# A change to a kernel

A Trainium2 kernel in raw Bass. Each change is traced through the code before it is run; then its result is given, and at the end why.

## The inputs

From the reference program:

~~~python
D_MODEL = 1024
BATCH = 1
SEQ = 256
DEPTH = 1
GRID_W = 64
CTX_LEN = 256
DN_HEADS = 8
DN_HEAD_DIM = 128
DN_WIDTH = DN_HEADS * DN_HEAD_DIM
SHORT_CONV = 5
CHUNK = 64
POOL_GROUPS = 4
POOL_WINDOWS = (2, 4, 8, 16)
POOL_WIDTH = D_MODEL
POOL_GROUP_DIM = POOL_WIDTH // POOL_GROUPS
D_MIX = DN_WIDTH + POOL_WIDTH
PROJ_SIZES = (3 * DN_WIDTH, 4 * DN_HEADS, DN_WIDTH, POOL_WIDTH, POOL_WIDTH)
D_PROJ = sum(PROJ_SIZES)
PROJ_SPLITS = tuple(int(s) for s in np.cumsum(PROJ_SIZES)[:-1])
EPS = 1e-6
DEPTH_2 = 2
N_MIXERS = 2
N_A = (DEPTH_2 + 1) // 2
N_B = DEPTH_2 // 2
N_MOD = 9
D_FF = 2816
CONV_DIM = D_MODEL
CONV_W = 3
MLA_HEADS = 8
QK_NOPE = 128
QK_ROPE = 64
QK_HEAD = QK_NOPE + QK_ROPE
V_HEAD = 128
Q_LORA = 256
KV_LORA = 128
ROPE_BASE = 10000.0
QK_SCALE = QK_HEAD ** -0.5
Q_BLOCK = 128
_drawn_inputs = setup_inputs
def setup_inputs(seed=0):
    out = dict(first_inputs(seed))
    for name, value in second_inputs(seed + 1).items():
        if name != "x":
            out[name + "_2"] = value
    return out
def setup_inputs(seed=0):
    import zlib
    import numpy as np
    out = dict(_drawn_inputs(seed))
    spreads = {}
    factors = {'b_mod': 4.547,
     'ctx_2': 4.112,
     'mla_g_qa_2': 8.0,
     'mla_g_kva_2': 6.451,
     'mla_g_q_2': 8.0,
     'mla_g_k_2': 8.0}
    for name, (base, spread) in spreads.items():
        noise = np.random.default_rng([zlib.crc32(name.encode()), seed]).standard_normal(out[name].shape)
        drawn = base * np.exp(spread * noise) if base else spread * noise
        out[name] = __import__('jax').numpy.asarray(drawn.astype(out[name].dtype))
    for name, factor in factors.items():
        out[name] = (out[name] * factor).astype(out[name].dtype)
    return out
~~~

## The kernel

This version passes the check below. Parts that the changes do not touch are left out, as marked.

~~~python
from contextlib import ExitStack
import numpy as np
import concourse.bass as bass
from concourse import mybir
F32 = mybir.dt.float32
F32R = mybir.dt.float32r
ACT = mybir.ActivationFunctionType
ALU = mybir.AluOpType
AX_X = mybir.AxisListType.X
P = 128
D = 1024
KT = D // P
# ... lines 13 to 16 left out
FT = FF // P
HALF = FT // 2
# ... lines 19 to 23 left out
NOPE, ROPE = 128, 64
QK_HEAD = NOPE + ROPE
TILES_PER_CHUNK = 8
CHUNK = TILES_PER_CHUNK * P
RING = 3
# ... lines 29 to 32 left out
CH_OUT = CH_IN + N_IN
N_OUT = 16
N_FFN = 2 * (2 * HALF + HALF * KT // TILES_PER_CHUNK)
CH_FFN = [CH_OUT + N_OUT, 0, 0, 0]
CH_SC = CH_FFN[0] + N_FFN
N_SC = 32
CH_FFN[1] = CH_SC + N_SC
CH_FFN[2] = CH_FFN[1] + N_FFN
CH_MLA = CH_FFN[2] + N_FFN
N_MLA = 17
CH_FFN[3] = CH_MLA + N_MLA
N_CHUNKS = CH_FFN[3] + N_FFN
AHEAD = 2
N_STREAM = N_CHUNKS + AHEAD + 1
# ... lines 47 to 57 left out
def late_plan():
    ups = [("up", h, f) for h in range(2) for f in range(HALF)]
    downs = [("down", h, d) for h in range(2) for d in range(KT)]
    first = [slot for slot in ups[0:8] for _ in range(2)]
    second = [ups[10]] * 2 + downs[0:8] + [slot for slot in ups[HALF:HALF + 3] for _ in range(2)]
    third = [slot for slot in ups[HALF + 5:2 * HALF] for _ in range(2)] + [downs[8]] * 2 + [downs[9]] * 2
    short = [ups[10]] * 2 + downs[0:6]
    slots, g = {}, LATE_GROUP0
    for n, plan in ((0, (first, second, third)), (1, (first, second, third)), (2, (first, short))):
# ... lines 67 to 130 left out
FFN_FIRST, SC_FIRST, IN_FIRST, OUT_FIRST, MLA_FIRST = 4, 6, 4, 6, 4
def mark_plan():
    stages = {}
    before = [0] * (N_CHUNKS + 1)
    groups_before = {}
    count = groups = 0
    def stage(name, first_chunk, sizes):
# ... lines 138 to 140 left out
        tile = first_chunk * TILES_PER_CHUNK
        for n in sizes:
            if n == MOVING_CHUNK:
                before[tile // TILES_PER_CHUNK] = count
                tile += TILES_PER_CHUNK
# ... lines 146 to 151 left out
            for j in range(turn.k):
                for _ in range(turn.groups):
                    if tile % TILES_PER_CHUNK == 0:
                        before[tile // TILES_PER_CHUNK] = count
                    tile += 1
                    if tile % TILES_PER_CHUNK == 0 or j == turn.k - 1:
# ... lines 158 to 165 left out
    for n in range(4):
        if n == 1:
            stage("sc", CH_SC, [Together(SC_FIRST, 8)] + [8] * (32 - SC_FIRST))
        if n == 3:
            stage("mla", CH_MLA, [Together(MLA_FIRST, 8)] + [2] * 12 + [1] * 8 + [MOVING_CHUNK] + [8] * 8)
        for half in range(2):
            stage(("ffn", n, half), CH_FFN[n] + half * N_FFN // 2,
                  [Together(FFN_FIRST, 8)] + [8] * (2 * HALF - FFN_FIRST) + [HALF] * KT)
    before[N_CHUNKS] = count
    return before, stages, groups_before
CHUNK_BEFORE, GROUP_DONE, GROUPS_BEFORE = mark_plan()
def two_block_kernel(nc, stream, modstream, tokens, ctx2, conds, cols_in, consts_in, rope_tab, count_in, out):
# ... lines 178 to 191 left out
    w_raw = sb("w_raw", [P, RING, CHUNK])
    w_hi = sb("w_hi", [P, RING, CHUNK], F32R)
    w_lo = sb("w_lo", [P, RING, CHUNK], F32R)
# ... lines 195 to 258 left out
    with Scope() as s:
# ... lines 260 to 262 left out
        with Scope() as s2:
            g_hi = s2("g_hi", [P, HALF, T], F32R)
            g_lo = s2("g_lo", [P, HALF, T], F32R)
# ... lines 266 to 290 left out
    raw_full = [sem(f"raw_full{i}") for i in range(RING)]
# ... lines 292 to 301 left out
    w_hi_ready = sem("w_hi_ready")
    w_lo_ready = sem("w_lo_ready")
# ... lines 304 to 346 left out
    def load_chunk(sp, i, slot):
        sp.dma_start(w_raw[:, slot, :], stream[i]).then_inc(raw_full[slot], 16)
    def mod_where(p):
        g, q = p // MOD_PARTS, p % MOD_PARTS
        return (g, q // 2, q % 2) if g < MOD_GROUPS - 1 else (g, q, 0)
    def mod_buffer(p):
        if p < MOD_EARLY:
            return mod_raw[:, p % 3, :], mod_full[p % 3], 16 * (p // 3 + 1)
        n, slot = divmod(p - MOD_EARLY, RECUR_RING)
        return mod_raw[:, slot, :], recur_full[slot], 16 * (n + 1)
    def load_mod(sp, p):
        g, k, half = mod_where(p)
        room, full, _ = mod_buffer(p)
        sp.dma_start(room, modstream[g * MOD_PARTS + 2 * k + half]).then_inc(full, 16)
    def load_late(sp, q):
        g, half, k = LATE_ORDER[q]
        if q >= LATE_RING:
            sp.wait_ge(late_used, q - LATE_RING + 1)
        sp.dma_start(late[:, q % LATE_RING, :], modstream[g * MOD_PARTS + 2 * k + half]).then_inc(late_full[q % LATE_RING], 16)
    def stream_loads(sp, first, last):
        while first < last and first % RING:
            sp.wait_ge(w_lo_ready, first - RING + 1)
            load_chunk(sp, first, first % RING)
            first += 1
        rounds = (last - first) // RING
        if rounds > 0:
            with sp.Fori(0, rounds) as r:
                for s_ in range(RING):
                    sp.wait_ge(w_lo_ready, r * RING + (first + s_ - RING + 1))
                    load_chunk(sp, r * RING + (first + s_), s_)
            first += rounds * RING
        while first < last:
            sp.wait_ge(w_lo_ready, first - RING + 1)
            load_chunk(sp, first, first % RING)
            first += 1
    IN_LOADS = N_IN + AHEAD + 1
    def sp_program(sp):
        sp.dma_start(cond[:], conds[:]).then_inc(cond_in, 16)
        for m in range(3):
            load_mod(sp, m)
        sp.dma_start(h[:], tokens[:]).then_inc(tokens_in, 16)
        sp.dma_start(cols[:], cols_in[:]).then_inc(const_in, 16)
        sp.dma_start(consts[:, 0:2, :], consts_in[:, 0:2, :]).then_inc(const_in, 16)
        for m in range(3, MOD_EARLY):
            sp.wait_ge(mod_used, m - 2)
            load_mod(sp, m)
        for i in range(RING):
            load_chunk(sp, i, i)
        sp.dma_start(consts[:, 2:, :], consts_in[:, 2:, :]).then_inc(masks_in, 16)
        sp.dma_start(inv_cnt[:], count_in[:]).then_inc(masks_in, 16)
        stream_loads(sp, RING, IN_LOADS)
        sp.wait_ge(normed, KT)
        sp.dma_start(h[:, :, L:T], ctx2[:]).then_inc(ctx2_in, 16)
        sp.wait_ge(mod_used, MOD_EARLY)
        for r in range(MOD_LATE - MOD_EARLY):
            if r >= RECUR_RING:
                sp.wait_ge(mod_used, MOD_EARLY + r - RECUR_RING + 1)
            load_mod(sp, MOD_EARLY + r)
            if r == 2:
                for i in range(IN_LOADS, IN_LOADS + RING):
                    sp.wait_ge(w_lo_ready, i - RING + 1)
                    load_chunk(sp, i, i % RING)
        sp.wait_ge(d_o, 8)
        at, q = IN_LOADS + RING, 0
        for n in range(3):
            for half in range(2):
                first = CH_FFN[n] + half * HALF_CHUNKS
                for place in [("up", f, 2 * f + 3) for f in range(HALF)] \
                        + [("down", d, 2 * HALF + HALF * d // TILES_PER_CHUNK + 3) for d in range(KT)]:
                    parts = LATE_SLOTS.get((n, place[0], half, place[1]), ())
                    if parts:
                        stream_loads(sp, at, first + place[2] + 1)
                        at = first + place[2] + 1
                    for _ in parts:
                        load_late(sp, q)
                        q += 1
        assert q == len(LATE_ORDER)
        stream_loads(sp, at, N_STREAM)
    def low_half(pool, i, slot):
        pool.wait_ge(w_hi_ready, i + 1)
# ... lines 427 to 444 stand in the diff
        nc.tensor.matmul(out_ap, wl, hi, start=start, stop=False)
        nc.tensor.matmul(out_ap, wh, hi, start=False, stop=False)
        if before_low is not None:
            before_low()
        return nc.tensor.matmul(out_ap, wh, lo, start=False, stop=stop)
    def linear(pe, key, sizes, first_chunk, rhs, width, group0=0, chunk_off=0, group_off=0,
               before=None, after=None):
        tile = first_chunk * TILES_PER_CHUNK
        first = group0
        for n in sizes:
            turn = n if isinstance(n, Together) else Together(1, n)
            for k in range(turn.k):
                for e in range(first, first + turn.groups):
                    g = GROUPS_BEFORE[key] + e
                    if k == 0 and g >= BANKS:
                        pe.wait_ge(groups_read, g - BANKS + 1 + group_off)
                    if tile % TILES_PER_CHUNK == 0:
                        pe.wait_ge(w_lo_ready, tile // TILES_PER_CHUNK + 1 + chunk_off)
                    before_low = before(e, k) if before is not None else None
                    hi, lo = rhs(e, k)
                    w = width(e) if callable(width) else width
                    last = product3(pe, bank[g % BANKS][:, 0:w], tile, hi, lo, k == 0, k == turn.k - 1,
                                    before_low)
                    tile += 1
                    if tile % TILES_PER_CHUNK == 0 or k == turn.k - 1:
                        last.then_inc(linear_done, 1)
            first += turn.groups
            if after is not None:
                for e in range(first - turn.groups, first):
                    after(e)
    def mod_part(pe, p):
        g, k, half = mod_where(p)
        room, full, count = mod_buffer(p)
        pe.wait_ge(full, count)
        if p % MOD_PARTS == 0 and g:
            pe.wait_ge(mod_copied, g)
        for jj in range(2):
            j = 2 * half + jj
            which = 0 if g * MOD_COLS + j * 512 < 3 * D else 1
            last = nc.tensor.matmul(bank[MOD_BANK][32 * j:32 * j + 32, :], cond[:, which, k, :],
                                    room[:, jj * 512:(jj + 1) * 512],
                                    start=(k == 0), stop=(k == KT - 1))
        last.then_inc(mod_used, 1)
    def mod_turn(pe, g, b=MISC_BANK):
        pe.wait_ge(mod_copied, g + 1)
        if g:
            pe.wait_ge(mod_ready, g)
        for t in range(4):
            last = nc.tensor.transpose(bank[b][:, t * P:(t + 1) * P], mod_row[:, t * P:(t + 1) * P],
                                       C(Const.IDENT))
        last.then_inc(mod_turned, 1)
    def late_sum(pe, g):
        pe.wait_ge(late_used, LATE_LAST[g])
        pe.wait_ge(mod_copied, g)
        for j in range(4 if g < MOD_GROUPS - 1 else 2):
            for c in range(2):
                last = nc.tensor.matmul(bank[MOD_BANK][32 * j:32 * j + 32, :], col(Cols.SEL + 7 - c, 32),
                                        late_acc[:, c, j, :], start=(c == 0), stop=(c == 1))
        last.then_inc(late_summed, 1)
    late_next = [0]
    def dve_late(dve, *slot):
        for g, half, k in LATE_SLOTS.get(slot, ()):
            q = late_next[0]
            late_next[0] += 1
            dve.wait_ge(late_full[q % LATE_RING], 16 * (q // LATE_RING + 1))
            if q:
                dve.wait_ge(late_used, q)
            if half == k == 0 and g > LATE_GROUP0:
                dve.wait_ge(late_summed, g - LATE_GROUP0)
            part = late[:, q % LATE_RING, :]
            for c in range(2):
                acc = late_acc[:, c, 2 * half:2 * half + 2, :].rearrange("p a b -> p (a b)")
                if k == 0:
                    last = nc.vector.tensor_scalar(acc, part, cond[:, 1, k, c:c + 1], None, ALU.mult)
                else:
                    last = nc.vector.scalar_tensor_tensor(acc, part, cond[:, 1, k, c:c + 1], acc, ALU.mult, ALU.add)
            last.then_inc(late_used, 1)
    def act_mod_copy(act, g):
        if g < LATE_GROUP0:
            act.wait_ge(mod_used, MOD_PARTS * (g + 1))
# ... lines 525 to 583 left out
    def dve_norm(dve, i, m, width):
# ... lines 585 to 587 left out
        def low(k):
            dve.wait_ge(norm_hi, KT * i + k + 1)
            shift = NORMS[i][1]
            for c, s_ in sides(width):
                last = nc.vector.scalar_tensor_tensor(n_lo[:, k, s_], nt[:, k % 2, s_],
                                                      mods[:, shift + k, c:c + 1],
                                                      n_hi[:, k, s_].bitcast(F32), ALU.add, ALU.subtract)
            last.then_inc(normed, 1)
        for k in range(KT):
            if k >= 2:
                dve.wait_ge(normed, KT * i + k - 1)
            for c, s_ in sides(width):
                last = nc.vector.scalar_tensor_tensor(nt[:, k % 2, s_], h[:, k, s_],
                                                      gains[:, i, k, c:c + 1], bank[MISC_BANK][:, s_],
# ... lines 602 to 613 left out
    def act_norm(act, i, m, width):
# ... lines 615 to 617 left out
        for k in range(KT):
            act.wait_ge(scaled, KT * i + k + 1)
            for c, s_ in sides(width):
                last = nc.scalar.activation(n_hi[:, k, s_], nt[:, k % 2, s_], ACT.Identity,
                                            bias=mods[:, shift + k, c:c + 1])
            last.then_inc(norm_hi, 1)
    def dve_square(dve, k, s_):
        if k == 0:
            step(nc.vector.tensor_tensor(sq_acc[:, s_], h[:, 0, s_], h[:, 0, s_], ALU.mult))
            return
        square = nc.vector.tensor_tensor(nt[:, k % 2, s_], h[:, k, s_], h[:, k, s_], ALU.mult)
# ... lines 629 to 632 left out
        ins = nc.vector.tensor_tensor(sq_acc[:, s_], sq_acc[:, s_], nt[:, k % 2, s_], ALU.add)
# ... lines 634 to 639 left out
    def split_ahead(act, i, chunk_off=0, mark_off=0, turn_off=0):
        c = i + AHEAD
        act.wait_ge(raw_full[c % RING], 16 * (c // RING + 1) + turn_off)
        if i >= 1:
            act.wait_ge(linear_done, CHUNK_BEFORE[i] + mark_off)
        nc.scalar.copy(w_hi[:, c % RING, :], w_raw[:, c % RING, :]).then_inc(w_hi_ready, 1)
# ... lines 646 to 720 left out
        before = pe_operands(pe, 0)
# ... lines 722 to 861 left out
    def dve_in(dve):
# ... lines 863 to 886 left out
        def u_low(ui):
            dve.wait_ge(u_hi_ready, ui + 1)
            nc.vector.tensor_tensor(u_lo[:, ui % 4, :], boxr[:, ui % 2].rearrange("p r c -> p (r c)"),
                                    u_hi[:, ui % 4, :].bitcast(F32), ALU.subtract).then_inc(u_lo_ready, 1)
# ... lines 891 to 904 left out
        for ui in range(8):
# ... lines 906 to 939 left out
            for r in range(ROWS):
                ins = nc.vector.scalar_tensor_tensor(r_[:, r], r_[:, r], 1.0 / counts[r], u[:, r, 8:8 + GRID_W],
                                                     ALU.mult, ALU.subtract)
# ... lines 943 to 959 left out
        for z in range(8):
# ... lines 961 to 974 left out
            if z == 6:
# ... lines 976 to 984 left out
                nc.vector.tensor_tensor(e_tail[:], tot[:], cum[:], ALU.subtract).then_inc(cum_ready, 1)
# ... lines 986 to 1004 left out
    MOD_SLOTS = {"first": 2, "last": 2}
# ... lines 1006 to 1039 left out
    def pe_recur(pe):
# ... lines 1041 to 1047 left out
        def four(fn, s_):
            for j in range(4):
                last = fn(j)
            last.then_inc(s_, 1)
# ... lines 1052 to 1128 left out
        def inverse(r):
# ... lines 1130 to 1137 left out
            some_mods(r, "first")
# ... lines 1139 to 1241 left out
    def act_recur(act):
# ... lines 1243 to 1269 left out
        for r, (step_, hg) in enumerate(ROUNDS):
# ... lines 1271 to 1273 left out
            mods_copied(r, "first")
# ... lines 1275 to 1372 left out
    def dve_recur(dve):
# ... lines 1374 to 1426 left out
        def state_sum(r, side):
# ... lines 1428 to 1435 left out
            for j in range(4):
                last = nc.vector.scalar_tensor_tensor(
                    st[:, j], st[:, j], e_tot[:, t, gc.start + j:gc.start + j + 1], b4(b0 + 2)[:, j],
                    ALU.mult, ALU.subtract)
# ... lines 1440 to 1449 left out
        for r, (step_, hg) in enumerate(ROUNDS):
# ... lines 1451 to 1458 left out
            turned_groups(r, "first")
# ... lines 1460 to 1478 left out
            for n, d, t, hs, b0, gc in batches:
                w = W[d]
                dve.wait_ge(p_rhs, n + 1)
                if step_:
                    dve.wait_ge(g_ks, n - 3)
                    for j in range(4):
                        last = nc.vector.scalar_tensor_tensor(
                            w["rhs"][:, j], b4(b0 + 2)[:, j], be_cum[:, t, gc.start + j:gc.start + j + 1],
                            w["rhs"][:, j], ALU.mult, ALU.subtract)
# ... lines 1488 to 1503 left out
            turned_groups(r, "last")
# ... lines 1505 to 1589 left out
    def dve_out(dve):
# ... lines 1591 to 1593 left out
        for i in range(4):
            dve.wait_ge(y_hi_ready, i + 1)
            nc.vector.tensor_tensor(y_pair(y_lo, i), y_pair(y_pool, i), y_pair(y_hi, i).bitcast(F32),
                                    ALU.subtract).then_inc(y_lo_ready, 1)
# ... lines 1598 to 1600 left out
        def out_low(i):
            dve.wait_ge(y_hi_ready, 5 + i)
            nc.vector.tensor_tensor(y_pair(y_lo, 4 + i), o_pairs[i], y_pair(y_hi, 4 + i).bitcast(F32),
                                    ALU.subtract).then_inc(y_lo_ready, 1)
# ... lines 1605 to 1634 left out
    HALF_CHUNKS, HALF_GROUPS = N_FFN // 2, 2 * HALF + KT
# ... lines 1636 to 1644 left out
    def halves(eng, n, body):
        if n == 3:
            with eng.Fori(0, 2) as half:
# ... lines 1648 to 1651 left out
    def pe_ffn(pe, n):
        i, m, _, hid0 = FFNS[n]
        w, key, first = ffn_width(n), ("ffn", n, 0), CH_FFN[n]
        pe_norm(pe, m, w, summed=n > 0)
        operands = pe_operands(pe, i)
        def body(half):
# ... lines 1658 to 1664 left out
            def before_up(g, k):
                late(g, k)
                return operands(g, k)
            def before_down(g, k):
                late(g, k)
                if g == 2 * HALF:
                    pe.wait_ge(hid_lo, half * HALF + (hid0 + k + 1))
            linear(pe, key, [Together(FFN_FIRST, KT)] + [KT] * (2 * HALF - FFN_FIRST), first,
                   lambda g, k: (n_hi[:, k, 0:w], n_lo[:, k, 0:w]), w,
                   chunk_off=half * HALF_CHUNKS, group_off=half * HALF_GROUPS, before=before_up)
            linear(pe, key, [HALF] * KT, first + 2 * HALF, lambda g, k: (g_hi[:, k, 0:w], g_lo[:, k, 0:w]), w,
                   group0=2 * HALF, chunk_off=half * HALF_CHUNKS, group_off=half * HALF_GROUPS, before=before_down)
        halves(pe, n, body)
    def finished(chunk, together):
        return [] if chunk < together - 1 else list(range(together)) if chunk == together - 1 else [chunk]
    def act_ffn(act, n):
        i, m, _, hid0 = FFNS[n]
        w, key = ffn_width(n), ("ffn", n, 0)
        g0 = GROUPS_BEFORE[key]
        act_norm(act, i, m, w)
        def late(half, g):
            if n < 3 and (n, half, g) in LATE_COPY:
                act_mod_copy(act, LATE_COPY[n, half, g])
        def body(half):
            def high(f):
                act.wait_ge(groups_read, half * HALF_GROUPS + (g0 + 2 * f + 2))
                nc.scalar.copy(g_hi[:, f, 0:w], prod[:, f % 2, 0:w]).then_inc(hid_hi, 1)
            for j in range(HALF_CHUNKS):
                for g in finished(j, FFN_FIRST):
                    f = g // 2
                    if g >= 2 * HALF or g % 2:
                        continue
                    act.wait_ge(linear_done, half * MARKS + GROUP_DONE[key][g])
                    late(half, g)
                    if f >= 2:
                        act.wait_ge(groups_read, half * HALF_GROUPS + (g0 + 2 * f - 2))
                    nc.scalar.activation(silu[:, f % 2, 0:w], bank[(g0 + g) % BANKS][:, 0:w],
                                         ACT.Silu).then_inc(gate_ready, 1)
                    if f:
                        high(f - 1)
                split_ahead(act, CH_FFN[n] + j + 1, mark_off=half * MARKS,
                            turn_off=half * (16 * HALF_CHUNKS // RING))
                if j == 2 * HALF - 1:
                    high(HALF - 1)
                if j >= 2 * HALF and (j - 2 * HALF) * TILES_PER_CHUNK % HALF < TILES_PER_CHUNK:
                    late(half, 2 * HALF + (j - 2 * HALF) * TILES_PER_CHUNK // HALF)
        halves(act, n, body)
    def dve_residual(dve, key, g_first, gate, w, d, mark_off=0, group_off=0, squares=True):
        g = GROUPS_BEFORE[key] + g_first + d
        dve.wait_ge(linear_done, mark_off + GROUP_DONE[key][g_first + d])
        for c, s_ in sides(w):
            last = nc.vector.scalar_tensor_tensor(h[:, d, s_], bank[g % BANKS][:, s_], gates[:, gate, d, c:c + 1],
                                                  h[:, d, s_], ALU.mult, ALU.add)
        last.then_inc(groups_read, 1)
        if squares:
            dve.wait_ge(groups_read, group_off + (g + 1))
            dve_square(dve, d, slice(0, w))
    def dve_ffn(dve, n):
        i, m, gate, hid0 = FFNS[n]
        w, key = ffn_width(n), ("ffn", n, 0)
        g0 = GROUPS_BEFORE[key]
        dve_norm(dve, i, m, w)
        squares = n < 3
        steps = SQUARE_STEPS if squares else 0
        def late(half, g, what, at):
            if n == 3:
                return
            if (n, half, g) in LATE_BIAS:
                dve_mod_bias(dve, LATE_BIAS[n, half, g])
                if LATE_LAST[LATE_BIAS[n, half, g]] == LATE_ENDS[n]:
                    dve.wait_ge(mod_ready, LATE_BIAS[n, half, g] + 1)
                    for which in LATE_USES[n][0]:
                        step(dve_gain(dve, which))
                    for which in LATE_USES[n][1]:
                        step(dve_gate(dve, which))
            dve_late(dve, n, what, half, at)
        def body(half):
            if n == 3:
                dve_loop[0] = half * steps
            def low(f):
# ... lines 1745 to 1751 stand in the diff
                if f >= 2:
                    dve.wait_ge(hid_lo, half * HALF + (hid0 + f - 1))
                nc.vector.tensor_tensor(prod[:, f % 2, 0:w], silu[:, f % 2, 0:w], bank[g % BANKS][:, 0:w],
                                        ALU.mult).then_inc(groups_read, 2)
                if f:
                    low(f - 1)
# ... lines 1758 to 1763 stand in the diff
        halves(dve, n, body)
        dve_loop[0] = 0
        if n == 3:
            assert dve_count[0] - before == steps
            dve_count[0] += steps
    def pe_sc(pe):
        i, m, _, hid0 = SC
        pe_norm(pe, m, T)
        linear(pe, "sc", [Together(SC_FIRST, KT)] + [KT] * (24 - SC_FIRST), CH_SC,
               lambda g, k: (n_hi[:, k, :], n_lo[:, k, :]), T,
               before=pe_operands(pe, i))
        def before(g, k):
            if g == 24:
                pe.wait_ge(hid_lo, hid0 + k + 1)
        linear(pe, "sc", [KT] * KT, CH_SC + 24, lambda g, k: (g_hi[:, k, :], g_lo[:, k, :]), T, group0=24,
               before=before)
    def act_sc(act):
        i, m, _, hid0 = SC
        g0 = GROUPS_BEFORE["sc"]
        act_norm(act, i, m, T)
        def high(ct):
            act.wait_ge(groups_read, g0 + 3 * ct + 3)
            nc.scalar.copy(g_hi[:, ct, :], prod[:, ct % 2, :]).then_inc(hid_hi, 1)
        for j in range(N_SC):
            for g in finished(j, SC_FIRST):
                ct = g // 3
                if g >= 24 or g % 3:
                    continue
                act.wait_ge(linear_done, GROUP_DONE["sc"][g])
                if ct >= 2:
                    act.wait_ge(groups_read, g0 + 3 * ct - 4)
                nc.scalar.copy(silu[:, ct % 2, :], bank[(g0 + g) % BANKS][:]).then_inc(gate_ready, 1)
                if ct:
                    high(ct - 1)
            split_ahead(act, CH_SC + j + 1)
            if j == 23:
                high(KT - 1)
    def dve_sc(dve):
        i, m, gate, hid0 = SC
        g0 = GROUPS_BEFORE["sc"]
        dve_norm(dve, i, m, T)
        step(nc.vector.memset(sc_pad[:], 0.0))
        conv_view = sc_conv[:].rearrange("p (a t) -> p a t", a=2)
        def low(ct):
            dve.wait_ge(hid_hi, hid0 + ct + 1)
            nc.vector.tensor_tensor(g_lo[:, ct, :], prod[:, ct % 2, :], g_hi[:, ct, :].bitcast(F32),
                                    ALU.subtract).then_inc(hid_lo, 1)
        for ct in range(KT):
            dve.wait_ge(gate_ready, hid0 + ct + 1)
            dve.wait_ge(linear_done, GROUP_DONE["sc"][3 * ct + 1])
            nc.vector.tensor_tensor(sc_pad[:, ct % 2, :, 1:1 + L],
                                    silu[:, ct % 2, :].rearrange("p (a t) -> p a t", a=2),
                                    bank[(g0 + 3 * ct + 1) % BANKS][:].rearrange("p (a t) -> p a t", a=2),
                                    ALU.mult).then_inc(groups_read, 2)
            dve.wait_ge(groups_read, g0 + 3 * ct + 2)
            for tap in range(3):
                src, wt = sc_pad[:, ct % 2, :, tap:tap + L], col(Cols.SC_CONV + 3 * ct + tap)
                if tap == 0:
                    step(nc.vector.tensor_scalar(conv_view, src, wt, None, ALU.mult))
                else:
                    step(nc.vector.scalar_tensor_tensor(conv_view, src, wt, conv_view, ALU.mult, ALU.add))
            dve.wait_ge(linear_done, GROUP_DONE["sc"][3 * ct + 2])
            if ct >= 2:
                dve.wait_ge(hid_lo, hid0 + ct - 1)
            nc.vector.tensor_tensor(prod[:, ct % 2, :], sc_conv[:], bank[(g0 + 3 * ct + 2) % BANKS][:],
                                    ALU.mult).then_inc(groups_read, 1)
            if ct:
                low(ct - 1)
        low(KT - 1)
        for d in range(KT):
            dve_residual(dve, "sc", 24, gate, T, d)
    l_sq, l_summed, l_ms, l_rs, l_scaled, l_hi, l_lo = (
        sem(f"lora_{n}") for n in ("sq", "summed", "ms", "rs", "scaled", "hi", "lo"))
    h_sq, h_sq_used, h_summed, h_ms, h_rs, h_scaled = (
        sem(f"head_{n}") for n in ("sq", "sq_used", "summed", "ms", "rs", "scaled"))
    rope_t, rope_turned, rope_done = (sem(f"rope_{n}") for n in ("t", "turned", "done"))
    s_ready, s_max, s_exp, s_norm, s_turned, s_copied, s_out, s_out_hi, s_out_lo = (
        sem(f"att_{n}") for n in ("scores", "max", "exp", "norm", "turned", "copied", "out", "out_hi", "out_lo"))
    h_bc = sem("head_bc")
    q_raw = probs_t
# ... lines 1844 to 1850 left out
    def pe_mla(pe):
# ... lines 1852 to 1856 left out
        linear(pe, "mla", [Together(MLA_FIRST, KT)], CH_MLA,
# ... lines 1858 to 1871 left out
        linear(pe, "mla", [2] * 12, CH_MLA + 4, lambda g, k: (c_hi[:, k, 0:L], c_lo[:, k, 0:L]), L, group0=UQ,
# ... lines 1873 to 1878 left out
        linear(pe, "mla", [1] * 8, CH_MLA + 7, lambda g, k: (c_hi[:, 2, :], c_lo[:, 2, :]), T, group0=UK,
# ... lines 1880 to 1898 left out
        chunk = CH_MLA + 8
        pe.wait_ge(w_lo_ready, chunk + 1)
        for vi in range(8):
# ... lines 1902 to 1905 left out
            w_h, w_l = (w[:, chunk % RING, half * 512:(half + 1) * 512] for w in (w_hi, w_lo))
# ... lines 1907 to 1971 left out
        linear(pe, "mla", [KT] * KT, CH_MLA + 9, lambda g, k: (n_hi[:, k, 0:L], n_lo[:, k, 0:L]), L, group0=WO,
               before=wait_out)
    def act_mla(act):
# ... lines 1975 to 1981 left out
        for j in range(3):
            split_ahead(act, CH_MLA + j + 1)
# ... lines 1984 to 1992 left out
        for j in range(3):
            split_ahead(act, CH_MLA + 4 + j)
# ... lines 1995 to 1998 left out
        split_ahead(act, CH_MLA + 7)
        for g in range(8):
            read(UK + g, k_nope[:, g, :], T)
        split_ahead(act, CH_MLA + 8)
# ... lines 2003 to 2029 left out
        for j in range(9):
            split_ahead(act, CH_MLA + 9 + j)
    def dve_mla(dve):
# ... lines 2033 to 2046 left out
        def latent_scale(n, w, parts):
# ... lines 2048 to 2051 left out
            for j in parts:
                dve.wait_ge(l_hi, j + 1)
                nc.vector.tensor_tensor(c_lo[:, j, 0:w], lat[j], c_hi[:, j, 0:w].bitcast(F32),
                                        ALU.subtract).then_inc(l_lo, 1)
# ... lines 2056 to 2100 left out
        for j in range(4):
# ... lines 2102 to 2105 left out
            for e in range(2):
                s_ = slice(e * ROPE, (e + 1) * ROPE)
                last = nc.vector.tensor_tensor(q_rope[s_, 2 * j + e, :], q_raw[s_, j, :],
                                               r_[s_, e * L:(e + 1) * L], ALU.mult)
            last.then_inc(h_scaled, 1)
        for hd in range(HEADS):
# ... lines 2112 to 2114 left out
            s_ = slice(hd % 2 * ROPE, (hd % 2 + 1) * ROPE)
            nc.vector.tensor_tensor(k_rope[s_, hd // 2, :], kr_rot[s_, :], r_[s_, :], ALU.mult).then_inc(h_scaled, 1)
# ... lines 2117 to 2130 left out
        def out_low(hd):
            dve.wait_ge(s_out_hi, hd + 1)
            nc.vector.tensor_tensor(n_lo[:, hd, 0:L], bank[6 + hd % 2][:, 0:L], n_hi[:, hd, 0:L].bitcast(F32),
                                    ALU.subtract).then_inc(s_out_lo, 1)
# ... lines 2135 to 2142 left out
    def store(sp):
        for d in range(KT):
            sp.wait_ge(groups_read, GROUPS_BEFORE[("ffn", 3, 1)] + 2 * HALF + d + 1)
# ... lines 2146 to 2195 left out
def _chunks(tiles):
    t = np.concatenate([x.reshape(-1, P, P) for x in tiles])
    return t.reshape(-1, TILES_PER_CHUNK, P, P).transpose(0, 2, 1, 3).reshape(-1, P, CHUNK)
def _together(tiles, n):
    return np.concatenate([x.reshape(-1, P, P) for x in (tiles[:n].swapaxes(0, 1), tiles[n:])])
def lay_out(i):
# ... lines 2202 to 2209 left out
    first = np.concatenate([_tiles(ab), _tiles(wk)])
    tail = {"u": _tiles(wu), "z_dn": _tiles(wz), "z_pool": _tiles(wzp), "pool": pool.reshape(2, 8, P, P)}
    seq = [_together(first, IN_FIRST), _tiles(wv), _tiles(wq)] + [tail[kind][n] for kind, n in IN_TAIL]
    seq.append(_together(_tiles(i["w_out"][0])[:, OUT_ORDER], OUT_FIRST))
    def ffn(layer, n):
        t1, t3 = _tiles(i["ffn_w1_2"][layer, n]), _tiles(i["ffn_w3_2"][layer, n])
        t2 = _tiles(i["ffn_w2_2"][layer, n])
        for half in range(2):
            a = slice(half * HALF, (half + 1) * HALF)
            seq.append(_together(np.stack([t1[a], t3[a]], axis=1).reshape(2 * HALF, KT, P, P), FFN_FIRST))
# ... lines 2220 to 2234 left out
    seq.append(np.zeros(((N_STREAM - N_CHUNKS) * TILES_PER_CHUNK, P, P), f))
    stream = _chunks(seq)
    assert stream.shape[0] == N_STREAM
# ... lines 2238 to 2308 left out
~~~

## The check

Each version is built for the chip and then run in the instruction-level simulator with its race detector on. The run must end, and the outputs must be finite and agree with the reference within bounds. A version can fail by a data race, a semaphore race, a deadlock, NaN or inf, wrong values, a read of memory that it has not written, or a refusal by the build. The simulator fills memory that was never written with NaN and refuses most reads of bytes that still belong to an earlier tile. The race detector takes semaphore waits and drains, with what follows from them, as order. Queue order serves between TensorE's matmuls and transposes, except in the row-tile case below; on another engine it does not order a compute instruction's write after an earlier compute instruction's read, whatever the distance. It also counts as data races, when nothing orders them, two engines on one PSUM bank and 32-partition quadrant, reads included; two matmuls from different row tiles of one tiling mode into one bank and quadrant; and two Pool instructions in which different Q7 cores both read or both write the same 16 partitions, the cores being counted from each operand's start partition. A wait on an engine's compute instruction covers its earlier compute instructions. Most reads of SBUF or PSUM bytes last written under another tensor's name are refused, padding included.

## Change 1, to the kernel above

~~~diff
--- before.py
+++ after.py
@@ -427,18 +427,27 @@
         nc.gpsimd.tensor_tensor(w_lo[:, slot, :], w_raw[:, slot, :], w_hi[:, slot, :].bitcast(F32),
                                 ALU.subtract).then_inc(w_lo_ready, 1)
     def low_halves(pool, first, last):
+        pool.wait_ge(w_lo_ready, first)
         with pool.Fori(0, (last - first) // RING) as r:
             for s_ in range(RING):
-                low_half(pool, r * RING + (first + s_), s_)
+                low_half(pool, r * RING + (first + s_), (first + s_) % RING)
+        for i in range(last - (last - first) % RING, last):
+            low_half(pool, i, i % RING)
+    def dve_low_half(dve, i):
+        dve.wait_ge(w_hi_ready, i + 1)
+        nc.vector.tensor_tensor(w_lo[:, i % RING, :], w_raw[:, i % RING, :], w_hi[:, i % RING, :].bitcast(F32),
+                                ALU.subtract).then_inc(w_lo_ready, 1)
     def pool_program(pool):
         before_recur = N_IN + AHEAD + 1
+        with pool.Fori(0, before_recur // RING) as r:
+            for s_ in range(RING):
+                low_half(pool, r * RING + s_, s_)
         assert before_recur % RING == 0
-        low_halves(pool, 0, before_recur)
         pool_recur(pool)
         pool_out(pool)
-        low_halves(pool, before_recur, N_STREAM)
-        for i in range(N_STREAM - N_STREAM % RING, N_STREAM):
-            low_half(pool, i, i % RING)
+        low_halves(pool, before_recur, CH_FFN[0] + RING)
+        low_halves(pool, CH_SC + RING, CH_FFN[1] + RING)
+        low_halves(pool, CH_MLA + RING, N_STREAM)
     def product3(pe, out_ap, tile, hi, lo, start, stop, before_low=None):
         slot, j = tile // TILES_PER_CHUNK % RING, tile % TILES_PER_CHUNK
         wh, wl = w_hi[:, slot, j * P:(j + 1) * P], w_lo[:, slot, j * P:(j + 1) * P]
@@ -1745,7 +1754,16 @@
                 dve.wait_ge(hid_hi, half * HALF + (hid0 + f + 1))
                 nc.vector.tensor_tensor(g_lo[:, f, 0:w], prod[:, f % 2, 0:w], g_hi[:, f, 0:w].bitcast(F32),
                                         ALU.subtract).then_inc(hid_lo, 1)
+            chunk = [0]
+            def low_halves_to(j):
+                if n < 3:
+                    while chunk[0] <= j:
+                        dve_low_half(dve, CH_FFN[n] + half * HALF_CHUNKS + chunk[0] + RING)
+                        chunk[0] += 1
+            if n < 3 and half == 0:
+                dve.wait_ge(w_lo_ready, CH_FFN[n] + RING)
             for f in range(HALF):
+                low_halves_to(max(2 * f, FFN_FIRST - 2))
                 g = g0 + 2 * f + 1
                 dve.wait_ge(gate_ready, half * HALF + (hid0 + f + 1))
                 dve.wait_ge(linear_done, half * MARKS + GROUP_DONE[key][2 * f + 1])
@@ -1758,6 +1776,7 @@
                 late(half, 2 * f + 1, "up", f)
             low(HALF - 1)
             for d in range(KT):
+                low_halves_to(2 * HALF + (HALF * d + HALF - 1) // TILES_PER_CHUNK)
                 dve_residual(dve, key, 2 * HALF, gate, w, d, half * MARKS, half * HALF_GROUPS, squares)
                 late(half, 2 * HALF + d, "down", d)
         before = dve_count[0]
~~~

### Trace

1. The hunks in order.
   - `low_halves` gains a wait on `w_lo_ready`, slots `(first + s_) % RING` and a Python tail.
   - New `dve_low_half` writes `w_lo` on Vector and increments `w_lo_ready`.
   - `pool_program` opens with its own loop, then covers three ranges with gaps.
   - `dve_ffn` gains `chunk`, `low_halves_to`, a handover wait on `w_lo_ready`, and one call before each up product and each residual.
   - No buffer, bank or shape is added.

2. Constants. KT = 8, HALF = 11, N_FFN = 2 * (22 + 11) = 66, HALF_CHUNKS = 33. N_IN is not printed, and the assert makes it divisible by 3. The input projections suggest 51 chunks, taken here with CH_IN = 0. Then before_recur = 54, CH_FFN[0] = 67, CH_SC = 133, CH_FFN[1] = 165, CH_FFN[2] = 231, CH_MLA = 297, CH_FFN[3] = 314, N_STREAM = 383.

3. Is every chunk made exactly once?
   - Pool makes 0..53 in the first loop.
   - `low_halves(54, 70)`: 5 rounds give 54..68, the tail is `range(69, 70)`.
   - Vector, n = 0: CH_FFN[0] + 3 + 0..65 = 70..135.
   - Pool (136, 168): 10 rounds give 136..165, tail 166, 167.
   - Vector, n = 1: 168..233, and n = 2: 234..299.
   - Pool (300, 383): 27 rounds give 300..380, tail 381, 382.
   
   There is no gap or overlap. Slot for i = 136: (136 + 0) % 3 = 1 = 136 % 3, and `r * RING` does not change it. The old form needed `first` divisible by 3; the new modulo serves 136.

4. Does each half of an FFN make 33 chunks? The up calls use max(2f, 2): f = 0 makes counters 0..2, f = 1 none, f = 2 makes 3 and 4, f = 10 ends at 20. The down calls end at 22 + (11d + 10) // 8: d = 0 at 23, d = 1 at 24, d = 2 at 26, d = 7 at 22 + 87 // 8 = 32. So 33 are made, and half 1 starts at CH + 33 + 3. Closed.

5. Semaphore race on `w_lo_ready`: can Pool and Vector increments be in flight together? Vector waits for `CH_FFN[n] + RING`, 70 at n = 0, which is Pool's last increment. Pool waits for 136 before chunk 136, which is all of Vector's. Vector waits for 168, then 234 (its own), and Pool waits for 300. Each handover waits for the full count, so every value has one producer, ordered after the previous one. Closed.

6. Data order, chunk 73 in slot 1. Vector waits `w_hi_ready` 74. The ACT copy that raised it first waited `raw_full`, so the DMA bytes are ordered. It also waited `linear_done` at `CHUNK_BEFORE[71]`, so PE has finished chunk 70, which it began after `w_lo_ready` 71. That orders PE's reads and Vector's earlier write of `w_lo` slot 1. ACT's own overwrite of `w_hi` follows Vector's read by the same chain. SP refills `w_raw` with chunk 73 only after `wait_ge(w_lo_ready, 71)`. At handovers Pool's write of 67..69 precedes Vector's 70..72 by the wait for 70. Closed.

7. Operands: both SBUF inputs and the output start at partition 0, so the two-input quadrant hazard that the Trainium skill gives for VectorE does not arise. `w_lo` is F32R, like `g_lo`, which Vector already writes with the same form. Sharing the port with GpSimd costs time only.

8. Deadlock among Vector, ACT and PE in the up part. Vector's counter c needs ACT trip c's `split_ahead(CH + c + 1)`, which needs PE chunk c finished.
   - f = 0: counters 0..2 need PE chunks 0..2, whose `w_lo` is ready; ACT trips 0..2 have empty `finished`. PE then has chunks 3..5 and completes groups 0..3. ACT trip 3 runs `high(0)`, needing product 0, which Vector issues next without needing counter 3.
   - f = 2: counters 3, 4 need ACT trip 4. It waits groups_read g0 + 2, and `high(1)` waits g0 + 4, both from products 0 and 1. PE chunk 4 needs chunk 4's `w_lo`, made at f = 0.
   - f = 10: counter 20 needs trip 20: `high(9)` needs product 9, done. PE group 21 has its `w_lo` from counter 18.
   
   Why 2 at f = 0? PE needs chunk 3 for groups 0..3 and chunk 3 comes from counter 0, so that is ample. The old wait on group 2f + 1 was already stronger toward PE. Closed.

9. The down part. d = 0 makes counters 21..23. PE chunks 22 and 23 have their `w_lo` (counters 19, 20). Group 22 needs `hid_lo` of all 11, supplied by `low(HALF - 1)`, printed before the loop. `high(10)` at trip 21 needs product 10, already issued. Chunk 23 holds tiles 8..15, so it includes 5 tiles of the next group. Its bank: `bank[6 + hd % 2]` and SC_FIRST = 6 point to BANKS = 6, so group 23 needs read count g0 + 18, met by product 8. d = 7 needs chunk 32, the last. Closed for these waits.

10. SP interleaves late loads; can a late load block a chunk Vector now needs? Up f loads through first + 2f + 3 before its late parts, and Vector before up f needs exactly 2f + 3 for f >= 2. At f = 0 it needs chunk 5, behind the late parts of up 0 and ahead of those of up 1 (place 5). Those two parts wait `late_used` q - LATE_RING + 1, met if LATE_RING >= 2, since all earlier parts are consumed. Down d needs 25 + (11d + 10) // 8, while down d + 1's parts come after 25 + (11d + 11) // 8. So only slot d's own parts, at most two, lie ahead. LATE_RING's value is left out; it indexes a ring of separate semaphores, `late_full[q % LATE_RING]`.

11. One dependence is new: before residual d Vector waits for a whole chunk containing the head of group d + 1. If PE's `late_sum` stood at that head and waited for slot d's `late_used`, there would be a cycle. The last down parts of a group are at half 1 d = 1 (`third`) and half 0 d = 5 (`short`). The cycle would need the sum in group 24 at k <= 1, or group 28 at k <= 5. The PE table (lines 67 to 130 and 1658 to 1664) is left out. The printed plans leave slots up 8 and 9, then half 1 up 3 and 4, empty between groups, which leaves room for a lagged sum. ACT's late copies sit after the split of their trip: before trip 26, which d = 2 needs, only groups 22 to 24 are visited, and slot down 1 is already done. No printed line makes a cycle.

12. Stage ends. FFN 1 makes up to 233 = CH_FFN[2] + 2, so PE can start FFN 2 before Vector's first call there. FFN 2 ends at 299 and Pool takes 300. n = 3 makes none on Vector, so `half` as a loop register is never used by `low_halves_to`. `dve_count` is untouched.

13. Weighing. Coverage, semaphore handover and slot order close by arithmetic. The riskiest new access is Vector's write of `w_lo` against PE's reads of the same slot, closed by `act.wait_ge(linear_done, CHUNK_BEFORE[i] + mark_off)` behind `w_hi_ready`. What remains is a deadlock through the unprinted late tables or LATE_RING. The forecast is a pass.

Verdict before the run: it passes the check (chance of passing: 83 in 100).

### Result

The version passed the check. It also gave the right result on a Trainium2 chip.

## Why change 1 passed

A near version deadlocked:

~~~text
DeadlockException: Deadlock detected!
simulate(): machine quiescent with 7 timeline(s) still parked — deadlock:
  Core 0: ACT waits for DVE, DVE waits for ACT.
  The program has branches, so an instruction said to be still to come may never run.
  Core 0: ACT is stuck at I-15276 (TensorCopy, kernel.py:1700): groups_read (Sem124) is 65 and must be >= 67. DVE I-18562 (TensorTensor, kernel.py:1772) would add 2, but comes 2 instructions after I-18559, where DVE is stuck; 196 more instructions would add to it.
[cut]
~~~

From that version to this one:

~~~diff
--- before.py
+++ after.py
@@ -1764,5 +1764,5 @@
                 dve.wait_ge(w_lo_ready, CH_FFN[n] + RING)
             for f in range(HALF):
-                low_halves_to(max(2 * f + 1, FFN_FIRST - 1))
+                low_halves_to(max(2 * f, FFN_FIRST - 2))
                 g = g0 + 2 * f + 1
                 dve.wait_ge(gate_ready, half * HALF + (hid0 + f + 1))
~~~

The rule comes from the code: Vector must issue product f before it waits for an ACT split that ACT issues only after reading that product. The `w_lo` half number c of a stage needs ACT trip c, whose `split_ahead(act, CH_FFN[n] + j + 1, ...)` raises `w_hi_ready`. Trip 3 is the first with finished groups. It handles groups 0 and 2, and at group 2 runs `high(0)` before its split. `high(0)` waits for `groups_read` at g0 + 2, which product 0 supplies.

`low_halves_to(max(2 * f, FFN_FIRST - 2))` stops at half 2 before product 0, so trip 3 is not needed. For f = 2 to 10 it stops at half 2f. Trip 2f runs `high(f - 1)`, which needs product f - 1, already issued.

The near version asks for `max(2 * f + 1, FFN_FIRST - 1)`, which is 3 at f = 0. Vector then waits for trip 3's split before product 0, and ACT waits in `high(0)` before that split. The message fits: an ACT TensorCopy sees `groups_read` at 65 and needs 67, so g0 is 65, and the DVE TensorTensor that would add 2 comes after the point where DVE is stuck. DVE's wait is not printed; it is likely `dve.wait_ge(w_hi_ready, i + 1)` for half 3.

The trace in hindsight. Step 8 decided it: ACT trip 3 runs `high(0)`, and Vector issues product 0 "without needing counter 3".

Step 11 is false in "ACT's late copies sit after the split of their trip". That holds for the down copies only; in the up part `late(half, g)` stands before `split_ahead`.

Step 2 assumed 51 input chunks and CH_IN = 0. Step 9 inferred BANKS = 6. Step 10 rested on the unprinted LATE_RING, and step 11 on the left-out late tables and PE lines. The pass settles that these close no cycle in this version; it does not reveal their values.

To carry over. When work that waits for another engine's later output is moved into a loop feeding that engine, find the first trip on which that engine waits for this loop's product before emitting the output, and check that the new work stops short of it, including any startup batch such as `Together(FFN_FIRST, 8)`.
